# A change to a kernel

A Trainium2 kernel in raw Bass. Each change is traced through the code before it is run; then its result is given, and at the end why.

## The inputs

From the reference program:

~~~python
D_MODEL = 1024
BATCH = 1
SEQ = 256
DEPTH = 2
N_BRANCH = 5
BRANCH_W = D_MODEL // 4
HG_HEADS = 4
HG_DK = BRANCH_W // HG_HEADS
HG_CHUNK = 64
CONF_K = 31
SC_K = 3
AT_HEADS = 4
AT_KV_HEADS = 2
AT_HD = BRANCH_W // AT_HEADS
AT_BLOCK = 128
AT_WINDOW = 128
REL_BUCKETS = 32
REL_MAX_DIST = 128
MEM_LEN = 256
MEM_HEADS = 4
MEM_HD = BRANCH_W // MEM_HEADS
EPS = 1e-6
IN_COLS = (
    BRANCH_W, BRANCH_W, BRANCH_W, BRANCH_W, BRANCH_W,
    BRANCH_W, BRANCH_W, BRANCH_W,
    BRANCH_W, BRANCH_W, BRANCH_W, BRANCH_W,
    BRANCH_W, AT_KV_HEADS * AT_HD, AT_KV_HEADS * AT_HD, BRANCH_W,
    BRANCH_W, BRANCH_W,
)
IN_WIDTH = sum(IN_COLS)
F32 = jnp.float32
HEAD_DIM = 64
ROPE_THETA = 10000.0
Q_BLOCK = 128
LN_EPS = 1e-5
NSA_HEADS = 8
NSA_KV_HEADS = 2
NSA_GROUP = NSA_HEADS // NSA_KV_HEADS
CMP_BLOCK = 32
CMP_STRIDE = 16
CMP_HIDDEN = 2 * HEAD_DIM
SLC_BLOCK = 64
SLC_TOPN = 16
WINDOW = 512
FORCE_BONUS = 1.0e4
MOBA_HEADS = 8
MOBA_BLOCK = 256
MOBA_TOPK = 3
SB_HEADS = 16
def setup_inputs(seed=0):
    out = dict(first_inputs(seed))
    for name, value in second_inputs(seed + 1).items():
        if name != "x":
            out[name + "_2"] = value
    return out
def setup_inputs(seed=0):
    import zlib
    import numpy as np
    out = dict(_drawn_inputs(seed))
    spreads = {}
    factors = {'conf_ln_b': 4.198,
     'attn_sink': 50.099,
     'mem_norm': 4.721,
     'nsa_cmp_pos_k_2': 64.0,
     'nsa_cmp_pos_v_2': 42.163,
     'moe_b_grp_2': 21.747,
     'moe_b_rt_2': 25.899,
     'hg_lb_logits': 2.794,
     'conf_dw_b': 4.245,
     'conf_ln_g': 3.189,
     'hg_onorm': 2.695,
     'rel_bias': 3.022}
    for name, (base, spread) in spreads.items():
        noise = np.random.default_rng([zlib.crc32(name.encode()), seed]).standard_normal(out[name].shape)
        drawn = base * np.exp(spread * noise) if base else spread * noise
        out[name] = jnp.asarray(drawn.astype(out[name].dtype))
    for name, factor in factors.items():
        out[name] = (out[name] * factor).astype(out[name].dtype)
    return out
~~~

## The kernel

This version passes the check below. Parts that the changes do not touch are left out, as marked.

~~~python
import math
from contextlib import ExitStack
import numpy as np
import concourse.bass as bass
from concourse import mybir
F32 = mybir.dt.float32
F32R = mybir.dt.float32r
I32 = mybir.dt.int32
U32 = mybir.dt.uint32
ALU = mybir.AluOpType
ACT = mybir.ActivationFunctionType
AX_X = mybir.AxisListType.X
P = 128
# ... lines 14 to 17 left out
CW = 256
GSLOTS = 8
# ... lines 20 to 36 left out
def nth(seen, signal):
    seen[signal.name] = seen.get(signal.name, 0) + 1
    return seen[signal.name]
def build(nc, io, out_dram, stop=None):
    x_d, mem_d = io["x"], io["mem"]
    DEPTH, D = io["norm_pre"].shape
    S = x_d.shape[1]
    M = mem_d.shape[1]
    W = io["conf_ln_g"].shape[1]
# ... lines 46 to 49 left out
    T, KT, CT = S // P, D // P, W // P
    HD = 64
    HEADS = W // HD
    NCH = D // CW
# ... lines 54 to 57 left out
    with ctx:
        sb = lambda name, shape, dt=F32: ctx.enter_context(nc.sbuf_tensor(name, shape, dt))
# ... lines 60 to 64 left out
        memT = sb("memT", [P, KT, M])
        MT = sb("MT", [P, KT, S])
# ... lines 67 to 70 left out
        HV = sb("HV", [P, T, W])
# ... lines 72 to 81 left out
        meanW = sb("meanW", [P, P])
# ... lines 83 to 85 left out
        lbs = sb("lbs", [P, 4, 8])
# ... lines 87 to 92 left out
        E2 = work[:, 0:1024].rearrange("p (a n) -> p a n", a=2)
        SC = work[:, 1024:3072].rearrange("p (h q n) -> p h q n", h=HEADS, q=4)
        KL = [work[:, 3072:3584], proj[:, 10, :]]
        QL = [work[:, 3584:4096], proj[:, 11, :]]
        gates = big[:, :].rearrange("p (g n) -> p g n", g=GSLOTS)
        XM = work[:, 2048:4096].rearrange("p (t d) -> p t d", t=T)
        hq, kf, kb, af, ab, bx, convc, sbb, aq, mq = (proj[:, i, :] for i in range(10))
        akd, mk = gain[:, 1, 0:512], gain[:, 1, 512:1024]
# ... lines 101 to 112 left out
        banks = [ctx.enter_context(nc.psum_tensor(f"bank{i}", [P, 512], F32)) for i in range(8)]
# ... lines 114 to 171 left out
        consts_made, rstd_ready, normed, memL_ready, tanh_ready, fe_ready, lnf_ready = map(
            sem, ("consts_made", "rstd_ready", "normed", "memL_ready", "tanh_ready", "fe_ready", "lnf_ready"))
        level_diff, level_exp, level_ops, h_rstd, y_ready, conv_ready = map(
            sem, ("level_diff", "level_exp", "level_ops", "h_rstd", "y_ready", "conv_ready"))
# ... lines 176 to 178 left out
        cf_sq, cf_rstd, cf_n, cf_e, lb_exp, lb_in = map(
            sem, ("cf_sq", "cf_rstd", "cf_n", "cf_e", "lb_exp", "lb_in"))
# ... lines 181 to 190 left out
        ve_done, se_done, pool_done = map(sem, ("ve_done", "se_done", "pool_done"))
        uses = [0] * 8
        held = set()
        items = {}
        turn = [0]
        def open_bank(pe, key, hold=False):
            b = turn[0]
            while b in held:
                b = (b + 1) % 8
            turn[0] = (b + 1) % 8
            if uses[b]:
                pe.wait_ge(emptied[b], uses[b])
            uses[b] += 1
            items[key] = (b, uses[b])
            if hold:
                held.add(b)
            return banks[b]
        def fills(key):
            held.discard(items[key][0])
            splits_by[key] = len(splits)
            return filled[items[key][0]], 1
        def filled_at(key):
            return filled[items[key][0]], items[key][1]
        def empties(key):
            return emptied[items[key][0]], 1
        def emptied_at(key):
            return emptied[items[key][0]], items[key][1]
        def own(signal):
            made[signal.name] = made.get(signal.name, 0) + 1
            return made[signal.name]
# ... lines 221 to 242 left out
        for l in range(DEPTH):
            for name, n in (("npre", KT // CT), ("nmem", KT // CT), ("dw", CONF_K), ("dwb", 1), ("lng", 1), ("lnb", 1),
# ... lines 245 to 249 left out
        def pcol(name, j, r=0):
            return PC[:, j, PROWS[name] + r:PROWS[name] + r + 1]
        rel_d = nc.dram_tensor("rel_spread", (AT_HEADS, P, 512), F32, kind="Internal")
        block = ctx.enter_context(nc.Block())
# ... lines 254 to 261 stand in the diff
        GATE_SEQ = [(n, j) for n in ORDER for j in range(NCH)]
# ... lines 263 to 269 stand in the diff
        comb = rt[:, 0:2 * N_EXP].rearrange("p (t e) -> p t e", t=T)
        def out_key(i):
            kind, h = SOFT[i]
# ... lines 273 to 278 left out
        def _(eng):
            pe = {}
            mm = nc.tensor.matmul
# ... lines 282 to 284 left out
            def transposes(tag, src, first=None, second=None):
                open_ = [open_bank(eng, (tag, i), hold=True) for i in range(KT // 2)]
                for t in range(T):
                    if (first, second)[t] is not None:
                        eng.wait_ge((first, second)[t], nth(pe, (first, second)[t]))
                    for i in range(KT // 2):
# ... lines 291 to 293 left out
                        if t == T - 1:
                            last.then_inc(*fills((tag, i)))
                for i in range(KT // 2):
                    eng.wait_ge(*emptied_at((tag, i)))
            def columns(key, parts, token_major=False, width=CW):
# ... lines 299 to 311 left out
                last.then_inc(*fills(key))
            def memory_columns(key, parts, token_major):
# ... lines 314 to 320 left out
                last.then_inc(*fills(key))
# ... lines 322 to 327 left out
            last.then_inc(*fills("params"))
            for l in range(DEPTH):
                transposes(("hT", l), XN, half_normed, normed)
                def project(key):
                    w_in, w_kv, c0 = io["w_in"][l], io["w_mem_kv"][l], AKV * W
                    if key == "mk":
                        eng.wait_ge(memL_ready, nth(pe, memL_ready))
# ... lines 335 to 343 left out
                def gate(g):
                    n, j = GATE_SEQ[g]
                    columns(("gate", l, g), [rows8(io["w_gate"][l, n], j * CW, CW)])
                def level(i):
                    eng.wait_ge(level_ops, nth(pe, level_ops))
                    K_, Q_ = KL[i % 2], QL[i % 2]
                    for par in range(2):
# ... lines 351 to 362 left out
                        last.then_inc(*fills(("lev", l, i, par)))
                def att_qk(i):
                    kind, h = ("mem", i) if i < HEADS else ("win", i - HEADS)
                    if i == 0:
                        eng.wait_ge(*emptied_at(("mk", l)))
                        eng.wait_ge(*emptied_at(("mq", l)))
                    if i == HEADS:
                        eng.wait_ge(*emptied_at(("aq", l)))
                        eng.wait_ge(*emptied_at(("ak", l)))
# ... lines 372 to 376 left out
                    for t in range(T):
                        last = mm(ps[:, t * S:(t + 1) * S], q_[r0:r0 + HD, ct * S + t * P:ct * S + (t + 1) * P],
                                  k_[r0:r0 + HD, kt * S:(kt + 1) * S], start=True, stop=True)
                    last.then_inc(*fills(key))
                def att_transpose(i):
                    eng.wait_ge(probs_ready, nth(pe, probs_ready))
                    key = ("pt", l, i)
                    ps = open_bank(eng, key)
# ... lines 385 to 388 left out
                    last.then_inc(*fills(key))
                def att_pv(i):
                    h = i % HEADS
                    key = ("pv", l, i // HEADS)
                    ps = open_bank(eng, key, hold=True) if h == 0 else banks[items[key][0]]
                    if i == 0:
                        eng.wait_ge(*emptied_at(("mv", l)))
                    if i == HEADS:
                        eng.wait_ge(*emptied_at(("av", l)))
                    eng.wait_ge(*emptied_at(("pt", l, i)))
                    r0, ct = (h % 2) * HD, h // 2
                    for s in range(T):
                        v_ = MV[:, s, h * HD:(h + 1) * HD] if i < HEADS else \
                            AV[:, s, (h // 2) * HD:(h // 2 + 1) * HD]
                        last = mm(ps[r0:r0 + HD, ct * S:(ct + 1) * S], v_, PT[:, i % 2, s, :],
# ... lines 404 to 410 stand in the diff
                    transposes("memT", XM)
                for key in PRE:
                    project(key)
                for i in range(len(LEVELS)):
                    level(i)
                    for key in FILL[i]:
                        project(key)
                for par in range(2):
                    eng.wait_ge(*emptied_at(("lev", l, len(LEVELS) - 1, par)))
                eng.wait_ge(*emptied_at(("hi", l)))
                key = ("ho", l)
                ps = open_bank(eng, key)
                for h in range(HEADS):
                    r0, ct = (h % 2) * HD, h // 2
                    for s in range(T):
                        rhs = SC[:, head_slot(h), 1:4:2, :] if s == 0 else SC[:, head_slot(h), 0:3:2, :]
                        last = mm(ps[r0:r0 + HD, ct * S:(ct + 1) * S], HV[:, s, h * HD:(h + 1) * HD], rhs,
                                  start=s == 0, stop=s == T - 1)
                last.then_inc(*fills(key))
                if l == 0:
                    eng.wait_ge(rel_loaded, 32)
                    eng.wait_ge(consts_made, nth(pe, consts_made))
                    for h in range(AT_HEADS):
                        ps = open_bank(eng, ("rel", h))
                        mm(ps[:, :], relrow[0:REL_BUCKETS + 1, h:h + 1].to_broadcast([REL_BUCKETS + 1, P]), reltab,
                           start=True, stop=True).then_inc(*fills(("rel", h)))
                for i in range(ASTEPS):
                    if i < 2 * HEADS:
                        att_qk(i)
                    if i < GSLOTS:
                        gate(i)
                    if i == 1:
                        eng.wait_ge(*emptied_at(("ho", l)))
                        key = ("hms", l)
                        ps = open_bank(eng, key)
                        mm(ps[:, :], mean64, KL[0], start=True, stop=True).then_inc(*fills(key))
                    if 1 <= i < 2 * HEADS + 1:
# ... lines 448 to 459 stand in the diff
                        eng.wait_ge(*emptied_at(("pv", l, (BR_MEM, BR_AT).index(n))))
                    else:
                        eng.wait_ge(y_ready, nth(pe, y_ready))
                    b = l * NBR + g // NCH
                    eng.wait_ge(branch_loaded[b % 2], 16 * (b // 2 + 1))
                    wb = wb_slots[b % 2].rearrange("p (k n) -> p k n", k=CT)
                    for j in range(NCH):
                        key = ("br", l, g)
                        ps = open_bank(eng, key)
                        for m in range(2):
                            for k in range(CT):
                                last = mm(ps[:, m * S:(m + 1) * S], wb[:, k, (2 * j + m) * P:(2 * j + m + 1) * P],
                                          YT[:, n, k, :], start=k == 0, stop=k == CT - 1)
                        last.then_inc(*fills(key))
# ... lines 474 to 487 stand in the diff
                    columns(("out", l, j), [rows8(io["w_out"][l], j * CW, CW)], True)
            if stop == "block1":
# ... lines 490 to 496 left out
            def turned(i):
                eng.wait_ge(*emptied_at(("rope", i)))
                ps = open_bank(eng, ("rot", i))
                mm(ps[:, :], rot, raw[i % 2], start=True, stop=True).then_inc(*fills(("rot", i)))
# ... lines 501 to 510 left out
            def compress(c):
# ... lines 512 to 527 left out
                last.then_inc(*fills(("cmp", c)))
            def second_layer(c):
                eng.wait_ge(gelu_done, nth(pe, gelu_done))
                if c == 0:
                    ps = open_bank(eng, "kcc")
                    mm(ps[:, 0:KV * NC_], w2k, gk[:, 0:KV * NC_], start=True, stop=True).then_inc(*fills("kcc"))
                else:
# ... lines 535 to 537 left out
                    last.then_inc(*fills("vcc"))
# ... lines 539 to 552 left out
            for par in range(2):
# ... lines 554 to 561 left out
                last.then_inc(*fills(("cl", par)))
            def full_qk(i):
# ... lines 564 to 574 left out
                last.then_inc(*fills(("fq", i)))
# ... lines 576 to 750 left out
        def _(eng):
# ... lines 752 to 769 left out
            for l in range(DEPTH):
# ... lines 771 to 773 left out
                for b, n in enumerate(ORDER):
                    if b < 2:
                        eng.wait_ge(*filled_at(("ho", l)))
                    else:
                        eng.wait_ge(*filled_at(("br", l, NCH * (b - 1) - 1)))
# ... lines 779 to 805 left out
        def _(eng):
            ac = {}
# ... lines 808 to 813 left out
            def rms_stats(src, dst, n, signal, eps=0, at=0, halves_=(None, None)):
                q, ln, r = (small[:, at + 2 * i:at + 2 * i + 2] for i in range(3))
                for t in range(T):
                    if halves_[t] is not None:
                        eng.wait_ge(halves_[t], nth(ac, halves_[t]))
                    act(dst[:, t, :], src[:, t, :], ACT.Square, accum_out=q[:, t:t + 1]).then_inc(se_done, 1)
                    eng.wait_ge(se_done, own(se_done))
                act(ln, q, ACT.Ln, scale=1.0 / n, bias=cst[:, eps:eps + 1]).then_inc(se_done, 1)
                eng.wait_ge(se_done, own(se_done))
                act(r, ln, ACT.Exp, scale=-0.5).then_inc(signal, 1)
                eng.wait_ge(signal, own(signal))
            def copy_out(key, dst, width=512, scale=1.0, part=P):
                eng.wait_ge(*filled_at(key))
                ps = banks[items[key][0]]
                act(dst, ps[0:part, 0:width], ACT.Copy, scale=scale).then_inc(*empties(key))
            def tanh_out(key, dst, then):
                eng.wait_ge(*filled_at(key))
                ps = banks[items[key][0]]
                act(dst, ps[:, :], ACT.Tanh, scale=0.5).then_inc(then, 1)
                eng.wait_ge(then, own(then))
            def gained(tag, name, l):
                for i in range(KT // 2):
                    eng.wait_ge(*filled_at((tag, i)))
                    ps = banks[items[(tag, i)][0]]
                    for k in range(2):
                        kk = 2 * i + k
                        ins = act(hH[:, kk, :], ps[:, k * S:(k + 1) * S], ACT.Copy,
                                  scale=pcol((name, l), kk % CT, kk // CT))
# ... lines 842 to 845 left out
            eng.wait_ge(consts_made, nth(ac, consts_made))
            tiles = lambda a: a.rearrange("p (t a) s -> p t (a s)", t=T)
            for l in range(DEPTH):
                if l == 0:
                    eng.dma_start(XM, mem_d.rearrange("b (t p) d -> p (b t) d", p=P)).then_inc(m_loaded, 16)
                rms_stats(X, tiles(MT[:, :, :]), D, rstd_ready, halves_=(x_half, x_ready) if l else (None, None))
                if l == 0:
                    eng.wait_ge(*filled_at("params"))
                    ps = banks[items["params"][0]]
                    act(PC[:, :, 0:n_rows], ps[:, 0:CT * P].rearrange("p (j r) -> p j r", j=CT)[:, :, 0:n_rows],
                        ACT.Copy).then_inc(*empties("params"))
                    eng.wait_ge(*emptied_at("params"))
                    eng.wait_ge(m_loaded, 16)
# ... lines 859 to 865 stand in the diff
                    act(E2[:, d_, :], ps[:, :], ACT.Tanh, scale=0.5).then_inc(*empties((key, l)))
                if l == 0:
# ... lines 868 to 883 stand in the diff
                ins.then_inc(memL_ready, 1)
                eng.wait_ge(memL_ready, own(memL_ready))
                flat3 = lambda a: a.rearrange("p t n -> p (t n)")
                def projected(key):
                    if key in ("cz", "sz", "mz", "az", "hz"):
                        n = dict(cz=BR_CF, sz=BR_SC, mz=BR_MEM, az=BR_AT, hz=BR_HG)[key]
                        tanh_out((key, l), flat3(YT[:, n]), tanh_ready)
                    elif key == "cb":
                        eng.wait_ge(*filled_at((key, l)))
                        ps = banks[items[(key, l)][0]]
                        act(convc, ps[:, :], ACT.Tanh, scale=0.5).then_inc(*empties((key, l)))
                    elif key == "av":
                        eng.wait_ge(*filled_at((key, l)))
                        ps = banks[items[(key, l)][0]]
                        act(AV[:, :, :], ps[:, :].rearrange("p (t n) -> p t n", t=T)[:, :, 0:2 * HD],
                            ACT.Copy).then_inc(*empties((key, l)))
                    elif key not in ("ca", "sv"):
                        dst = dict(sc=sct, sb=sbb, mq=mq, mk=mk, mv=flat3(MV[:, :, :]), aq=aq, ak=akd)[key]
                        copy_out((key, l), dst, scale=HD ** -0.5 if key in ("mq", "aq") else 1.0)
                def gate(g):
                    n = l * len(GATE_SEQ) + g
                    if n >= GSLOTS:
                        m = n - GSLOTS
                        eng.wait_ge(*emptied_at(("br", m // len(GATE_SEQ), m % len(GATE_SEQ))))
                    if n == 0:
                        eng.wait_ge(rel_stored, 16)
                    eng.wait_ge(*filled_at(("gate", l, g)))
                    ps = banks[items[("gate", l, g)][0]]
                    act(gates[:, n % GSLOTS, :], ps[:, :], ACT.Tanh, scale=0.5).then_inc(*empties(("gate", l, g)))
                for key in PRE:
                    projected(key)
                for i in range(len(LEVELS)):
                    if LEVELS[i]:
                        eng.wait_ge(level_diff, nth(ac, level_diff))
                        act(E2[:, :, :], E2[:, :, :], ACT.Abs).then_inc(se_done, 1)
                        eng.wait_ge(se_done, own(se_done))
                        act(E2[:, :, :], E2[:, :, :], ACT.Exp, scale=-1.0).then_inc(level_exp, 1)
                        eng.wait_ge(level_exp, own(level_exp))
                    if i:
                        for key in FILL[i - 1]:
                            projected(key)
                for key in FILL[len(LEVELS) - 1]:
                    projected(key)
                eng.wait_ge(*filled_at(("ho", l)))
                ps = banks[items[("ho", l)][0]]
                act(KL[1], ps[:, :], ACT.Copy).then_inc(se_done, 1)
                eng.wait_ge(se_done, own(se_done))
                act(KL[0], ps[:, :], ACT.Square).then_inc(*empties(("ho", l)))
                if l == 0:
                    for h in range(AT_HEADS):
                        copy_out(("rel", h), relwide[:, h, :])
                    eng.wait_ge(sink_loaded, 16)
                for i in range(ASTEPS):
                    if i < 2 * HEADS:
                        eng.wait_ge(max_ready, nth(ac, max_ready))
# ... lines 939 to 946 left out
                    if i < GSLOTS:
                        gate(i)
                    if i == 1:
# ... lines 950 to 952 left out
                        act(KL[0], ps[:, :], ACT.Ln, bias=cst[:, 0:1]).then_inc(*empties(("hms", l)))
                        eng.wait_ge(*emptied_at(("hms", l)))
                        act(KL[0], KL[0], ACT.Exp, scale=-0.5).then_inc(h_rstd, 1)
# ... lines 956 to 965 stand in the diff
                ps = banks[items[("cvar", l)][0]]
                act(QL[0][:, 0:S], ps[:, 0:S], ACT.Ln, bias=cst[:, 0:1]).then_inc(*empties(("cvar", l)))
                eng.wait_ge(*emptied_at(("cvar", l)))
                act(QL[0][:, 0:S], QL[0][:, 0:S], ACT.Exp, scale=-0.5).then_inc(cf_rstd, 1)
                eng.wait_ge(cf_rstd, own(cf_rstd))
# ... lines 971 to 977 stand in the diff
                scrap = flat2(PT[:, 0])
                for j in range(NCH):
# ... lines 980 to 984 left out
                for t in range(T):
                    act(scrap[:, 0:NCH], q8[:, t, :], ACT.Copy, accum_out=small[:, t:t + 1]).then_inc(se_done, 1)
                    eng.wait_ge(se_done, own(se_done))
                act(small[:, 2:4], small[:, 0:2], ACT.Ln, scale=1.0 / D, bias=cst[:, 0:1]).then_inc(se_done, 1)
                eng.wait_ge(se_done, own(se_done))
                act(rstd, small[:, 2:4], ACT.Exp, scale=-0.5).then_inc(rstd_ready, 1)
# ... lines 991 to 993 left out
            def ln_rsqrt():
                load_table(LN_EXP)
                eng.wait_ge(ln_var, nth(ac, ln_var))
                act(stat[:, 8:10], stat[:, 5:8:2], ACT.Ln, bias=cst[:, 2:3]).then_inc(se_done, 1)
                eng.wait_ge(se_done, own(se_done))
                act(stat[:, 10:12], stat[:, 8:10], ACT.Exp, scale=-0.5).then_inc(ln_rstd, 1)
                eng.wait_ge(ln_rstd, own(ln_rstd))
            def plain(tag):
                for i in range(KT // 2):
                    eng.wait_ge(*filled_at((tag, i)))
                    ps = banks[items[(tag, i)][0]]
                    act(flat2(hH[:, 2 * i:2 * i + 2, :]), ps[:, :], ACT.Copy).then_inc(high_ready, 1)
                    eng.wait_ge(high_ready, own(high_ready))
            eng.wait_ge(x_ready, nth(ac, x_ready))
            plain(("xT", 0))
            eng.wait_ge(pads_made, nth(ac, pads_made))
            eng.wait_ge(trig_arg, nth(ac, trig_arg))
            act(sin, ang, ACT.Sin).then_inc(se_done, 1)
            eng.wait_ge(se_done, own(se_done))
            act(cos, ang, ACT.Sin, scale=0.5).then_inc(trig_done, 1)
# ... lines 1014 to 1017 left out
            act(v2(VVc)[0:HD], v2(ps[:, :])[0:HD], ACT.Copy).then_inc(se_done, 1)
            eng.wait_ge(se_done, own(se_done))
            act(v2(VVc)[HD:P, :, 0:S - 1], v2(ps[:, :])[HD:P, :, 1:S], ACT.Copy).then_inc(*empties("vc"))
# ... lines 1021 to 1023 left out
            act(GA, ps[:, :].rearrange("p (t n) -> p t n", t=T)[:, :, 0:3 * NSA_H], ACT.Tanh, scale=0.5).then_inc(*empties("ga"))
            def compressed(c):
                eng.wait_ge(*filled_at(("cmp", c)))
                ps = banks[items[("cmp", c)][0]]
                act(cmpb[:, c:c + 1], ps[:, 32:33], ACT.Copy).then_inc(gelu_bias, 1)
                eng.wait_ge(gelu_bias, own(gelu_bias))
                eng.wait_ge(gelu_arg, nth(ac, gelu_arg))
                act(gt[:, 0:30], gt[:, 0:30], ACT.Tanh, scale=0.7978845608028654).then_inc(gelu_tanh, 1)
                eng.wait_ge(gelu_tanh, own(gelu_tanh))
            def spread_values():
# ... lines 1034 to 1041 left out
                ins.then_inc(*empties("vcc"))
            for i in range(9):
                if i >= 2:
                    eng.wait_ge(roped, nth(ac, roped))
# ... lines 1046 to 1052 left out
            for c in range(2):
                eng.wait_ge(*filled_at(("vm", c)))
                ps = banks[items[("vm", c)][0]]
                act(VM[:, :, c * CW:(c + 1) * CW], ps[:, :].rearrange("p (t n) -> p t n", t=T), ACT.Copy).then_inc(*empties(("vm", c)))
            def soft_exps(i):
                eng.wait_ge(max_ready, nth(ac, max_ready))
# ... lines 1059 to 1065 left out
                ins.then_inc(*empties(("fq", i)))
# ... lines 1067 to 1125 left out
            for i in range(SB_H + 3):
# ... lines 1127 to 1131 left out
                if i < SB_H:
# ... lines 1133 to 1138 left out
                    act(sp, sp, ACT.Ln, bias=cst[:, 1:2]).then_inc(sp_ln, 1)
# ... lines 1140 to 1146 left out
        def _(eng):
            ve = {}
            v = nc.vector
            tt, ts, stt = v.tensor_tensor, v.tensor_scalar, v.scalar_tensor_tensor
            def split_for(key, ahead=1):
                upto = min(len(splits), (splits_by[key] if key else 0) + ahead)
                for n in range(done_splits[0], upto):
                    _, _, _, width = chunks[splits[n]]
                    cut = lambda a: a.rearrange("p (k n) -> p k n", k=KT)[:, :, 0:width] if width < CW else a
                    raw_w, high, low = cut(ring[:, splits[n] % RING, :]), cut(wH[:, n % 2, :]), cut(wL[:, n % 2, :])
                    eng.wait_ge(*landed_at(splits[n]))
                    if n >= 2:
                        eng.wait_ge(*done_at(chunks[splits[n - 2]][1]))
                    v.tensor_copy(high, raw_w).then_inc(ve_done, 1)
                    eng.wait_ge(ve_done, own(ve_done))
                    tt(low, raw_w, high, ALU.subtract).then_inc(split_ready, 1)
                done_splits[0] = max(done_splits[0], upto)
            def low_parts(tag, name=None, l=0):
                for i in range(KT // 2):
# ... lines 1166 to 1174 left out
                    ins.then_inc(*empties((tag, i)))
            def split_tile(dst_h, dst_l, src, signal):
                v.tensor_copy(dst_h, src).then_inc(ve_done, 1)
                eng.wait_ge(ve_done, own(ve_done))
                tt(dst_l, src, dst_h, ALU.subtract).then_inc(signal, 1)
# ... lines 1180 to 1188 left out
            def sigmoid_of(e):
                ts(e, e, 0.5, 0.5, ALU.mult, ALU.add).then_inc(ve_done, 1)
                eng.wait_ge(ve_done, own(ve_done))
            def silu_bank(key, dst):
# ... lines 1193 to 1197 left out
                stt(dst, dst, 1.0, ps[:, :], ALU.add, ALU.mult).then_inc(*empties(key))
# ... lines 1199 to 1206 left out
            q4 = lambda i, l: lbs[:, i, 4 * l:4 * l + 4].rearrange("p (j d) -> p j d", j=CT)
            tt(q4(2, 0), lg[0], lg[1], ALU.max).then_inc(ve_done, 1)
            eng.wait_ge(ve_done, own(ve_done))
            tt(q4(0, 0), lg[0], q4(2, 0), ALU.subtract).then_inc(ve_done, 1)
            eng.wait_ge(ve_done, own(ve_done))
            tt(q4(0, 1), lg[1], q4(2, 0), ALU.subtract).then_inc(lb_in, 1)
            eng.wait_ge(lb_in, own(lb_in))
            split_for(("hb", 0))
# ... lines 1215 to 1223 left out
            tt(q4(1, 0), q4(0, 0), q4(0, 0), ALU.subtract).then_inc(ve_done, 1)
            eng.wait_ge(ve_done, own(ve_done))
            tt(q4(1, 1), q4(0, 0), q4(0, 1), ALU.add).then_inc(ve_done, 1)
            eng.wait_ge(ve_done, own(ve_done))
            tt(q4(1, 1), q4(1, 1), q4(0, 0), ALU.subtract).then_inc(ve_done, 1)
# ... lines 1229 to 1234 stand in the diff
            normalise(XM, XM, mrstd, (None, m_normed))
            eng.wait_ge(early_loaded, 16)
            for l in range(DEPTH):
                if l:
                    eng.wait_ge(rstd_ready, nth(ve, rstd_ready))
                    normalise(X, XN, rstd, (half_normed, normed))
                    low_parts(("hT", l), "npre", l)
                for d_, (key, k_, a_) in enumerate((("hf", kf, af), ("hb", kb, ab))):
# ... lines 1243 to 1256 stand in the diff
                        s = slice(j * S, (j + 1) * S)
                        v.tensor_tensor_scan(a_[:, s], ones_row, E2[:, d_, s], 0.0, ALU.mult, ALU.add)\
                            .then_inc(ve_done, 1)
                        eng.wait_ge(ve_done, own(ve_done))
                tt(bx, ab, E2[:, 1, :], ALU.subtract).then_inc(ve_done, 1)
                eng.wait_ge(ve_done, own(ve_done))
                split_for(("hq", l))
                eng.wait_ge(*emptied_at(("hq", l)))
                if l == 0:
                    for i in range(KT // 2):
                        eng.wait_ge(*emptied_at(("memT", i)))
                tiles3 = lambda a: a.rearrange("p (c n) -> p c n", c=CT)
                def projected(key):
                    if key == "cb":
                        split_for((key, l))
                        eng.wait_ge(*emptied_at((key, l)))
                        sigmoid_of(convc)
                    elif key == "ca":
                        split_for((key, l))
                        eng.wait_ge(*filled_at((key, l)))
                        ps = banks[items[(key, l)][0]]
                        tt(convs[:, :, CONF_K // 2:CONF_K // 2 + S], tiles3(ps[:, :]), tiles3(convc),
                           ALU.mult).then_inc(*empties((key, l)))
                        split_for((key, l))
                        eng.wait_ge(*emptied_at((key, l)))
                    elif key == "sv":
                        split_for(("sc", l))
                        eng.wait_ge(*emptied_at(("sc", l)))
                        split_for((key, l))
                        eng.wait_ge(*filled_at((key, l)))
                        ps = banks[items[(key, l)][0]]
                        tt(scw[:, :, 1:1 + S], tiles3(ps[:, :]), tiles3(sct), ALU.mult).then_inc(*empties((key, l)))
                        split_for((key, l))
                        eng.wait_ge(*emptied_at((key, l)))
                    elif key in ("cz", "sz", "mz", "az", "hz"):
                        n = dict(cz=BR_CF, sz=BR_SC, mz=BR_MEM, az=BR_AT, hz=BR_HG)[key]
                        silu_bank((key, l), flat(YT[:, n]))
                    if key == "sz":
                        for j in range(CT):
                            y = sct[:, j * S:(j + 1) * S]
                            ts(y, scw[:, j, 0:S], pcol(("scw", l), j, 0), None, ALU.mult).then_inc(ve_done, 1)
                            eng.wait_ge(ve_done, own(ve_done))
                            for k in range(1, SC_K):
                                stt(y, scw[:, j, k:k + S], pcol(("scw", l), j, k), y, ALU.mult, ALU.add)\
                                    .then_inc(ve_done, 1)
                                eng.wait_ge(ve_done, own(ve_done))
                        split_for(("sb", l))
                        eng.wait_ge(*emptied_at(("sb", l)))
                        stt(sct, sct, 0.5, sbb, ALU.mult, ALU.mult).then_inc(ve_done, 1)
                        eng.wait_ge(ve_done, own(ve_done))
                        y = flat(YT[:, BR_SC])
                        split_for(("sz", l))
                        eng.wait_ge(*emptied_at(("sz", l)))
                        tt(y, y, sct, ALU.mult).then_inc(y_ready, 1)
                        eng.wait_ge(y_ready, own(y_ready))
                def taps(step):
                    for j, k in TAPS[step * PER_STEP:(step + 1) * PER_STEP]:
                        c = convc[:, j * S:(j + 1) * S]
                        u = convs[:, j, k:k + S]
                        w = pcol(("dw", l), j, k)
                        if k == 0:
                            ins = ts(c, u, w, pcol(("dwb", l), j), ALU.mult, ALU.add)
                        else:
                            ins = stt(c, u, w, c, ALU.mult, ALU.add)
                        done = conv_ready if (j, k) == TAPS[-1] else ve_done
                        ins.then_inc(done, 1)
                        eng.wait_ge(done, own(done))
                def level_prepare(i):
                    h = LEVELS[i]
                    K_, Q_ = KL[i % 2], QL[i % 2]
                    if h == 0:
                        v.tensor_copy(Q_, hq).then_inc(ve_done, 1)
# ... lines 1329 to 1345 left out
                    lo, hi = slice(0, h), slice(h, 2 * h)
# ... lines 1347 to 1349 left out
                    tt(blk(K_)[:, :, hi], blk(kb)[:, :, hi], e1[:, :, hi], ALU.mult).then_inc(ve_done, 1)
                    eng.wait_ge(ve_done, own(ve_done))
                    tt(blk(Q_)[:, :, hi], blk(hq)[:, :, hi], e0[:, :, hi], ALU.mult).then_inc(ve_done, 1)
                    eng.wait_ge(ve_done, own(ve_done))
                    tt(blk(Q_)[:, :, lo], blk(hq)[:, :, lo], e1[:, :, lo], ALU.mult).then_inc(level_ops, 1)
                    eng.wait_ge(level_ops, own(level_ops))
                def level_scores(i):
                    h = LEVELS[i]
                    for par in range(2):
# ... lines 1359 to 1371 left out
                        ins.then_inc(*empties(("lev", l, i, par)))
                        split_for(("lev", l, i, par))
                        eng.wait_ge(*emptied_at(("lev", l, i, par)))
                def softmax_front(i):
# ... lines 1376 to 1382 left out
                    if i < HEADS:
                        v.tensor_copy(flat(Lx), ps[:, :]).then_inc(*empties(("qk", l, i)))
                    else:
                        tt(Lx, ps[:, :].rearrange("p (t n) -> p t n", t=T), relb[:, i - HEADS], ALU.add).then_inc(*empties(("qk", l, i)))
# ... lines 1387 to 1390 left out
                    if i >= HEADS:
                        k = l * AT_HEADS + i - HEADS
                        ts(mx[:, 0:T], mx[:, 0:T], sinkb[:, k:k + 1], None, ALU.max).then_inc(ve_done, 1)
                        eng.wait_ge(ve_done, own(ve_done))
                    ts(negm[:, 0:T], mx[:, 0:T], -1.0, None, ALU.mult).then_inc(max_ready, 1)
                    eng.wait_ge(max_ready, own(max_ready))
                def softmax_back(i):
                    split_for(("gate", l, min(i, GSLOTS - 1)))
# ... lines 1399 to 1404 left out
                    for t in range(T):
                        ins = ts(L[:, i % 2, t, :], L[:, i % 2, t, :], rden[:, t:t + 1], None, ALU.mult)
                    ins.then_inc(probs_ready, 1)
                    eng.wait_ge(probs_ready, own(probs_ready))
                for i in range(len(LEVELS)):
                    level_prepare(i)
                    if i == 0:
# ... lines 1412 to 1418 stand in the diff
                level_scores(len(LEVELS) - 1)
                for key in FILL[len(LEVELS) - 1]:
                    projected(key)
                for i in range(ASTEPS):
                    if i < 2 * HEADS:
                        if l == 0 and i == HEADS:
# ... lines 1425 to 1431 stand in the diff
                        split_for(("gate", l, 1))
                        eng.wait_ge(h_rstd, nth(ve, h_rstd))
                        stt(KL[1], KL[1], pcol(("onorm", l), 0), KL[0], ALU.mult, ALU.mult).then_inc(ve_done, 1)
# ... lines 1435 to 1438 left out
                    if i in (HEADS + 1, 2 * HEADS + 1):
                        a = i // HEADS - 1
                        y = flat(YT[:, (BR_MEM, BR_AT)[a]])
                        split_for(("pv", l, a))
                        eng.wait_ge(*filled_at(("pv", l, a)))
                        ps = banks[items[("pv", l, a)][0]]
# ... lines 1445 to 1458 stand in the diff
                    tt(cc, cc, QL[0][:, 0:S].unsqueeze(1).to_broadcast([P, CT, S]), ALU.mult).then_inc(ve_done, 1)
                    eng.wait_ge(ve_done, own(ve_done))
                    for j in range(CT):
                        ins = ts(convc[:, j * S:(j + 1) * S], convc[:, j * S:(j + 1) * S], pcol(("lng", l), j),
                                 pcol(("lnb", l), j), ALU.mult, ALU.add)
# ... lines 1464 to 1466 left out
                    stt(QL[0], QL[0], 1.0, convc, ALU.add, ALU.mult).then_inc(ve_done, 1)
                    eng.wait_ge(ve_done, own(ve_done))
                    y = flat(YT[:, BR_CF])
                    stt(y, QL[0], 0.25, y, ALU.mult, ALU.mult).then_inc(y_ready, 1)
# ... lines 1471 to 1477 stand in the diff
                    split_for(("br", l, g))
                    eng.wait_ge(*filled_at(("br", l, g)))
                    ps = banks[items[("br", l, g)][0]]
                    gs = gates[:, (l * len(GATE_SEQ) + g) % GSLOTS, :]
                    dst = flat(MT[:, 2 * j:2 * j + 2, :])
                    first = n == ORDER[0]
                    stt(dst if first else tmp, gs, 1.0, ps[:, :], ALU.add, ALU.mult).then_inc(*empties(("br", l, g)))
# ... lines 1485 to 1489 left out
                    if n == ORDER[-1]:
                        split_tile(flat(hH[:, 2 * j:2 * j + 2, :]), flat(hL[:, 2 * j:2 * j + 2, :]), dst, merged)
                for j in range(NCH):
# ... lines 1493 to 1495 left out
                    ts(XN[:, :, j * CW:(j + 1) * CW], ps[:, :].rearrange("p (t n) -> p t n", t=T),
                                0.5, None, ALU.mult).then_inc(*empties(("out", l, j)))
# ... lines 1498 to 1509 left out
            def layer_norm(sources, n):
                for key, t0, t1, c0, c1 in sources:
# ... lines 1512 to 1516 left out
                    stt(b, a, ALPHA, src, ALU.mult, ALU.add).then_inc(*empties(key))
# ... lines 1518 to 1532 left out
                for t in range(T):
                    stt(XN[:, t, :], XN[:, t, :], stat[:, 4 + 2 * t:5 + 2 * t], gain[:, 0, :],
                        ALU.subtract, ALU.mult).then_inc(ve_done, 1)
# ... lines 1536 to 1547 left out
            ts(ang, ang, invf, None, ALU.mult).then_inc(ve_done, 1)
            eng.wait_ge(ve_done, own(ve_done))
            ts(angn, ang, 1.0 / (2 * math.pi), 12582912.0, ALU.mult, ALU.add).then_inc(ve_done, 1)
            eng.wait_ge(ve_done, own(ve_done))
            ts(angn, angn, -12582912.0, None, ALU.add).then_inc(ve_done, 1)
# ... lines 1553 to 1559 left out
            ts(ang, ang, 3.1415925, -3.1415925, ALU.min, ALU.max).then_inc(trig_arg, 1)
# ... lines 1561 to 1564 left out
            ts(cos, cos, -2.0, 1.0, ALU.mult, ALU.add).then_inc(ve_done, 1)
# ... lines 1566 to 1845 left out
    for b, lo, hi in t5_segments(N_BUCKETS, P):
# ... lines 1847 to 1856 left out
def packed(inputs):
    arrays = {name: np.ascontiguousarray(inputs[name]) for name in _INS}
    D, W = arrays["x"].shape[2], arrays["conf_ln_g"].shape[1]
# ... lines 1860 to 1874 left out
    HD, S, n_exp = arrays["hg_onorm"].shape[1], arrays["x"].shape[1], arrays["moe_w_gate_2"].shape[1]
# ... lines 1876 to 1890 left out
~~~

## The check

Each version is built for the chip and then run in the instruction-level simulator with its race detector on. The run must end, and the outputs must be finite and agree with the reference within bounds. A version can fail by a data race, a semaphore race, a deadlock, NaN or inf, wrong values, a read of memory that it has not written, or a refusal by the build. The simulator fills memory that was never written with NaN and refuses most reads of bytes that still belong to an earlier tile. The race detector takes semaphore waits and drains, with what follows from them, as order. Queue order serves between TensorE's matmuls and transposes, except in the row-tile case below; on another engine it does not order a compute instruction's write after an earlier compute instruction's read, whatever the distance. It also counts as data races, when nothing orders them, two engines on one PSUM bank and 32-partition quadrant, reads included; two matmuls from different row tiles of one tiling mode into one bank and quadrant; and two Pool instructions in which different Q7 cores both read or both write the same 16 partitions, the cores being counted from each operand's start partition. A wait on an engine's compute instruction covers its earlier compute instructions. Most reads of SBUF or PSUM bytes last written under another tensor's name are refused, padding included.

## Change 1, to the kernel above

~~~diff
--- before.py
+++ after.py
@@ -254,8 +254,8 @@
         AKV = 13
         BR_HG, BR_CF, BR_SC, BR_AT, BR_MEM = range(5)
         ORDER = (BR_SC, BR_HG, BR_MEM, BR_AT, BR_CF)
-        PRE = ("cb", "ca")
-        FILL = (("cz", "sc"), ("sv", "sb"), ("sz", "mq"), ("mk", "mv"), ("mz", "aq"), ("ak",), ("av",), ("az",),
+        PRE = ("cb", "ca", "cz")
+        FILL = (("sc",), ("sv", "sb"), ("sz", "mq"), ("mk", "mv"), ("mz", "aq"), ("ak",), ("av",), ("az",),
                 ("hz",))
         COL = dict(hq=0, hf=1, hb=2, hi=3, hz=4, ca=5, cb=6, cz=7, sb=8, sc=9, sv=10, sz=11, aq=12, az=14, mq=15,
                    mz=16)
@@ -263,7 +263,8 @@
         LEVELS = [128, 64, 32, 16, 8, 4, 2, 1, 0]
         ASTEPS = 2 * HEADS + 2
         TAPS = [(j, k) for j in range(CT) for k in range(CONF_K)]
-        PER_STEP = -(-len(TAPS) // (len(LEVELS) - 1 + ASTEPS - 1))
+        PER_STEP = 4
+        MEAN_AT, VAR_AT, CONF_AT = 6, 9, 11
         head_slot = lambda h: h // 2 + 2 * (h % 2)
         SOFT = [(kind, 2 * a + b) for a in range(NSA_H // 2) for b in range(2) for kind in ("slc", "win")]
         SOFT += [("moba", h) for h in range(MOBA_H)]
@@ -404,7 +405,7 @@
                                   start=s == 0, stop=s == T - 1)
                     if h == HEADS - 1:
                         last.then_inc(*fills(key))
-                for key in ("hq", "hf", "hb", "hi"):
+                for key in ("hf", "hb", "hq", "hi"):
                     project(key)
                 if l == 0:
                     eng.wait_ge(m_normed, nth(pe, m_normed))
@@ -448,12 +449,6 @@
                         att_transpose(i - 1)
                     if 2 <= i < 2 * HEADS + 2:
                         att_pv(i - 2)
-                eng.wait_ge(conv_ready, nth(pe, conv_ready))
-                key = ("cmean", l)
-                ps = open_bank(eng, key)
-                for j in range(CT):
-                    last = mm(ps[:, 0:S], meanW[:, :], convc[:, j * S:(j + 1) * S], start=j == 0, stop=j == CT - 1)
-                last.then_inc(*fills(key))
                 g = 0
                 for n in ORDER:
                     if n in (BR_MEM, BR_AT):
@@ -474,14 +469,21 @@
                         g += 1
                         if g + GSLOTS - 1 < len(GATE_SEQ):
                             gate(g + GSLOTS - 1)
-                    if n == ORDER[0]:
-                        eng.wait_ge(cf_sq, nth(pe, cf_sq))
-                        key = ("cvar", l)
-                        ps = open_bank(eng, key)
-                        for j in range(CT):
-                            last = mm(ps[:, 0:S], meanW[:, :], QL[0][:, j * S:(j + 1) * S], start=j == 0,
-                                      stop=j == CT - 1)
-                        last.then_inc(*fills(key))
+                        if g == MEAN_AT:
+                            eng.wait_ge(conv_ready, nth(pe, conv_ready))
+                            key = ("cmean", l)
+                            ps = open_bank(eng, key)
+                            for j in range(CT):
+                                last = mm(ps[:, 0:S], meanW[:, :], convc[:, j * S:(j + 1) * S], start=j == 0, stop=j == CT - 1)
+                            last.then_inc(*fills(key))
+                        if g == VAR_AT:
+                            eng.wait_ge(cf_sq, nth(pe, cf_sq))
+                            key = ("cvar", l)
+                            ps = open_bank(eng, key)
+                            for j in range(CT):
+                                last = mm(ps[:, 0:S], meanW[:, :], QL[0][:, j * S:(j + 1) * S], start=j == 0,
+                                          stop=j == CT - 1)
+                            last.then_inc(*fills(key))
                 for j in range(NCH):
                     eng.wait_ge(merged, nth(pe, merged))
                 for j in range(NCH):
@@ -859,7 +861,6 @@
                     rms_stats(XM, tiles(MT[:, :, :]), D, m_rstd, 0, 6)
                 load_table(EXP_TANH)
                 gained(("hT", l), "npre", l)
-                copy_out(("hq", l), hq)
                 for d_, key in enumerate(("hf", "hb")):
                     eng.wait_ge(*filled_at((key, l)))
                     ps = banks[items[(key, l)][0]]
@@ -868,16 +869,15 @@
                     eng.wait_ge(lb_in, nth(ac, lb_in))
                     act(lbs[:, 1, :], lbs[:, 0, :], ACT.Exp).then_inc(lb_exp, 1)
                     eng.wait_ge(lb_exp, own(lb_exp))
+                for d_, a_ in enumerate((af, ab)):
+                    eng.wait_ge(fe_ready, nth(ac, fe_ready))
+                    act(E2[:, d_, :], E2[:, d_, :], ACT.Ln).then_inc(lnf_ready, 1)
+                    eng.wait_ge(lnf_ready, own(lnf_ready))
+                copy_out(("hq", l), hq)
                 copy_out(("hi", l), HV[:, :, :].rearrange("p t n -> p (t n)"))
                 if l == 0:
                     for i in range(KT // 2):
                         copy_out(("memT", i), memT[:, 2 * i:2 * i + 2, :].rearrange("p k s -> p (k s)"))
-                for d_, a_ in enumerate((af, ab)):
-                    eng.wait_ge(fe_ready, nth(ac, fe_ready))
-                    act(E2[:, d_, :], E2[:, d_, :], ACT.Ln).then_inc(lnf_ready, 1)
-                    eng.wait_ge(lnf_ready, own(lnf_ready))
-                if l == 0:
-                    for i in range(KT // 2):
                         eng.wait_ge(*emptied_at(("memT", i)))
                 for k in range(KT):
                     ins = act(MT[:, k, :], memT[:, k, :], ACT.Copy, scale=pcol(("nmem", l), k % CT, k // CT))
@@ -956,10 +956,12 @@
                         eng.wait_ge(h_rstd, own(h_rstd))
                     if 1 <= i < 2 * HEADS + 1:
                         copy_out(("pt", l, i - 1), PT[:, (i - 1) % 2].rearrange("p s n -> p (s n)"))
+                for g in range(GSLOTS, GSLOTS + MEAN_AT):
+                    gate(g)
                 eng.wait_ge(*emptied_at(("cmean", l)))
                 act(QL[0], convc, ACT.Square).then_inc(cf_sq, 1)
                 eng.wait_ge(cf_sq, own(cf_sq))
-                for g in range(GSLOTS, GSLOTS + NCH):
+                for g in range(GSLOTS + MEAN_AT, GSLOTS + VAR_AT):
                     gate(g)
                 load_table(LN_EXP)
                 eng.wait_ge(*filled_at(("cvar", l)))
@@ -971,7 +973,7 @@
                 eng.wait_ge(cf_n, nth(ac, cf_n))
                 act(QL[0], convc, ACT.Tanh, scale=0.5).then_inc(cf_e, 1)
                 eng.wait_ge(cf_e, own(cf_e))
-                for g in range(GSLOTS + NCH, len(GATE_SEQ)):
+                for g in range(GSLOTS + VAR_AT, len(GATE_SEQ)):
                     gate(g)
                 load_table(LN_EXP)
                 q8 = stat[:, 0:T * NCH].rearrange("p (t j) -> p t j", t=T)
@@ -1229,6 +1231,10 @@
             eng.wait_ge(ve_done, own(ve_done))
             ts(lbs[:, 2, :], lbs[:, 1, :], -1.0, 1.0, ALU.mult, ALU.add).then_inc(ve_done, 1)
             eng.wait_ge(ve_done, own(ve_done))
+            ts(lbs[:, 2, :], lbs[:, 2, :], 0.5, None, ALU.mult).then_inc(ve_done, 1)
+            eng.wait_ge(ve_done, own(ve_done))
+            tt(lbs[:, 1, :], lbs[:, 1, :], lbs[:, 2, :], ALU.add).then_inc(ve_done, 1)
+            eng.wait_ge(ve_done, own(ve_done))
             LB = lambda i, l, j, d_: lbs[:, i, 4 * l + 2 * j + d_:4 * l + 2 * j + d_ + 1]
             eng.wait_ge(m_loaded, 16)
             eng.wait_ge(m_rstd, nth(ve, m_rstd))
@@ -1243,14 +1249,12 @@
                     e = E2[:, d_, :]
                     split_for((key, l))
                     eng.wait_ge(*emptied_at((key, l)))
-                    sigmoid_of(e)
                     for j in range(CT):
                         ts(e[:, j * S:(j + 1) * S], e[:, j * S:(j + 1) * S], LB(2, l, j, d_), LB(1, l, j, d_),
                            ALU.mult, ALU.add).then_inc(ve_done, 1)
                         eng.wait_ge(ve_done, own(ve_done))
                     ts(k_, e, -1.0, 1.0, ALU.mult, ALU.add).then_inc(fe_ready, 1)
                     eng.wait_ge(fe_ready, own(fe_ready))
-                split_for(("hi", l))
                 for d_, a_ in enumerate((af, ab)):
                     eng.wait_ge(lnf_ready, nth(ve, lnf_ready))
                     for j in range(CT):
@@ -1412,7 +1416,6 @@
                         for key in PRE:
                             projected(key)
                     else:
-                        taps(i - 1)
                         level_scores(i - 1)
                         for key in FILL[i - 1]:
                             projected(key)
@@ -1425,7 +1428,7 @@
                             eng.wait_ge(bias_loaded, 16 * T)
                             eng.wait_ge(sink_loaded, 16)
                         softmax_front(i)
-                    taps(len(LEVELS) - 1 + i)
+                    taps(i)
                     if i < 2 * HEADS:
                         softmax_back(i)
                     if i == 2:
@@ -1445,14 +1448,15 @@
                         stt(y, y, 0.5, ps[:, :], ALU.mult, ALU.mult).then_inc(*empties(("pv", l, a)))
                         split_for(("pv", l, a))
                         eng.wait_ge(*emptied_at(("pv", l, a)))
-                split_for(("cmean", l))
-                eng.wait_ge(*filled_at(("cmean", l)))
-                ps = banks[items[("cmean", l)][0]]
                 cc = tiles3(convc)
-                tt(cc, cc, ps[:, 0:S].unsqueeze(1).to_broadcast([P, CT, S]), ALU.subtract)\
-                    .then_inc(*empties(("cmean", l)))
-                split_for(("cmean", l))
-                eng.wait_ge(*emptied_at(("cmean", l)))
+                def conformer_centre():
+                    split_for(("cmean", l))
+                    eng.wait_ge(*filled_at(("cmean", l)))
+                    ps = banks[items[("cmean", l)][0]]
+                    tt(cc, cc, ps[:, 0:S].unsqueeze(1).to_broadcast([P, CT, S]), ALU.subtract)\
+                        .then_inc(*empties(("cmean", l)))
+                    split_for(("cmean", l))
+                    eng.wait_ge(*emptied_at(("cmean", l)))
                 def conformer_end():
                     split_for(("cvar", l))
                     eng.wait_ge(cf_rstd, nth(ve, cf_rstd))
@@ -1471,7 +1475,11 @@
                     eng.wait_ge(y_ready, own(y_ready))
                 tmp = flat(L[:, 0])
                 for g, (n, j) in enumerate(GATE_SEQ):
-                    if g == NCH:
+                    if ASTEPS + g < -(-len(TAPS) // PER_STEP):
+                        taps(ASTEPS + g)
+                    if g == MEAN_AT + 1:
+                        conformer_centre()
+                    if g == CONF_AT:
                         conformer_end()
                     split_for(("gate", l, g))
                     eng.wait_ge(*emptied_at(("gate", l, g)))
~~~

### Trace

**Step 1. Hunks in diff order.**
- 254: `cz` moves from `FILL[0]` to `PRE`.
- 263: `PER_STEP = 4`; `MEAN_AT, VAR_AT, CONF_AT = 6, 9, 11`.
- 404: the PE projects hf, hb, hq, hi.
- 448/474: the `cmean` matmuls move into the branch loop and the `cvar` matmuls to a later place in it (banks, `conv_ready`, `cf_sq`).
- 859/868: on ScalarE both Ln passes on E2 come before the copies of hq, hi and memT; the memT waits join the copy loop.
- 956/971: gates 8..13, 14..16 and 17..19 are placed around Square and the cvar work.
- 1229: `lbs` rows 2 and 1 are folded.
- 1243: `sigmoid_of(e)` and `split_for(("hi", l))` are removed.
- 1412/1425: taps leave the levels; `taps(i)` runs in attention.
- 1445/1471: `conformer_centre` becomes a function; the remaining taps, the centre and the end run inside the branch loop.

**Step 2. Gate arithmetic.** Before: s = 0.5t + 0.5, then f = (1−lb)s + lb. Now row 2 is A = 0.5(1−lb) and row 1 is lb + A, so f = A·t + A + lb, which is the same. Each new op is followed by `eng.wait_ge(ve_done, own(ve_done))`, so the in-place row 2 write precedes its read by the add. At t = −1 the result is fl(lb+A) − A, which is not negative. Layer 0 has lb = 0 from `q4(1, 0)`, giving exactly 0.5t + 0.5. The values hold within rounding.

**Step 3. Tap counts.** CT = 2, so there are 62 taps and ceil(62/4) = 16 steps. Attention does steps 0..9 (taps 0..39). In the branch loop `ASTEPS + g < 16` holds for g = 0..5, steps 10..15; step 15 has taps 60 and 61, and the last increments `conv_ready`. All taps run once, each waited on. `convc` is overwritten at k = 0 only after `ca` used it: PRE finishes in the levels, with a wait on `emptied_at((key, l))`.

Could `convs` be clobbered while it lives longer? Printed SBUF writes in the branch loop before g = 6 go to MT, L[:,0], convc, wH, wL, gates and wb slots. The wb loads of b < 2 already started at `filled_at(("ho", l))`, while taps ran before this change. Its allocation line is left out; nothing printed overlaps it.

**Step 4. Branch-loop deadlock.** PE bank sequence: br0, g8, br1, g9, br2, g10, br3, g11, br4, g12, br5, g13, cmean, br6, g14, br7, g15, br8, g16, cvar, br9, g17, br10, g18, br11, g19, br12. Each entry waits for the one eight places earlier.
- cmean waits for br4 emptied and for `conv_ready`; VectorE produces the latter at g = 5 before touching br5. No cycle.
- VectorE empties br6, then reaches the centre at g = 7; cmean was issued before br6.
- ScalarE does g8..g13 first; g13 needs br5, emptied at g = 5. Then it waits on cmean, does Square, and runs g14..g16. g16 needs br8, emptied at g = 8, which needs gate 8.
- cvar needs g13 emptied and `cf_sq`; br9 needs cmean; br10 needs g14; br11 needs g15; br12 needs g16. All of these precede `conformer_end` at g = 11.
- `conformer_end` needs `cf_rstd`, hence cvar, issued after br8. g17..g19 need br9..br11; br11 is emptied after the end, and gate 17 is not read before g = 17.

Weight splits: `split_for(("br", l, g))` covers gate g+7 plus one. Gate 16 is split at g = 8, gate 17 at g = 9, before their use. The loop advances.

**Step 5. Races there.** Square reads convc after the centre subtract, through `emptied_at(("cmean", l))`. PE reads QL[0] after `cf_sq`; ScalarE overwrites QL[0][:,0:S] only after `filled_at(("cvar", l))`. VectorE next writes convc after `cf_rstd`, which follows Square. `y_ready` counts are still SC 1, HG 2, CF 3, in PE's order. The bank counters serialise readers and writers. No fault.

**Step 6. hf, hb, hq, hi.** At start, `split_for(("hb", 0))` covered hq, hf, hb, hi; now hf, hb, hq, whose third split waits for hf's matmul. That is less than before. ScalarE's tanh of hf and hb and `lb_exp` need only those two. `fe_ready` rises after E2 is transformed; Ln follows; `lnf_ready` feeds the scans. Then `split_for(("hq", l))` covers hi as its one ahead, before VectorE waits on hq. ScalarE copies hq, then hi, then memT; each memT copy is followed by its own wait, before `act(MT[:, k, :], memT...)`. HV at layer 1 was last read by ho, whose fill ScalarE awaited. This part closes.

**Step 7. cz in PRE.** ScalarE runs PRE before `level_diff` of level 0, and now it must see cz filled. VectorE reaches its own PRE only after `level_prepare(0)`, which depends on `level_exp`. So cb, ca and cz must be split before that wait. The printed calls stop at hi: hf 0, hb 1, hq 2, hi 3. Who splits 4, 5 and 6? The middle of `level_prepare` is left out.

Evidence on those lines comes from old level 5: ScalarE performs FILL[3] = ("mk", "mv") before `level_exp` 5. VectorE's `projected` has no branch for mk or mv, and `split_for(("lev", l, 3, par))` reaches only mq plus one. If memory columns use the same split ring, mv must have been split inside unseen lines before `level_exp` 5, most naturally in `level_prepare`. A split there at level 0 that reaches ca with its one ahead, or PRE's last key, covers cz. The splits themselves can proceed: cz waits on cb's matmul, and the banks are free (hq's bank is emptied before).

The exact key is unseen, so this remains the open risk; printed lines neither close it nor prove a cycle.

**Step 8. Other FILL effects.** FILL[0] is now only sc. `projected("sc")` on VectorE does nothing, but the lev 0 split plus one reaches sc. `tanh_ready` still counts cz first on both engines. YT[:, BR_CF] at layer 1 is written long after layer 0's last br. Closed.

**Step 9. Weighing.** Arithmetic, tap counts, bank rotation and the moved conformer waits all hold. The riskiest new access is Square's write of QL[0] amid branches, closed by `eng.wait_ge(*emptied_at(("cmean", l)))`. The remaining danger is a hang at cz in PRE, resting on the unseen split inside `level_prepare`; the old level 5 argues that such a split exists. The forecast is a pass, with deadlock as the alternative.

Verdict before the run: it passes the check (chance of passing: 69 in 100).

### Result

The version deadlocked.

~~~text
DeadlockException: Deadlock detected!
simulate(): machine quiescent with 11 timeline(s) still parked — deadlock:
  Core 0: DVE waits for ACT, ACT waits for PE, PE waits for DVE.
  Core 0: DVE is stuck at I-13712 (TensorTensor, kernel.py:1352): level_exp (Sem136) is 0 and must be >= 1. ACT I-12380 (Activation, kernel.py:920) would add 1, but comes 4 instructions after I-12373, where ACT is stuck; 15 more instructions would add to it.
  Core 0: ACT is stuck at I-12373 (Activation, kernel.py:894): bank5_filled (Sem105) is 1 and must be >= 2. PE I-349 (Matmult, kernel.py:311) would add 1, but comes 48 instructions after I-301, where PE is stuck; 57 more instructions would add to it.
  Core 0: PE is stuck at I-301 (EventSemaphore, just before kernel.py:311): split_ready (Sem179) is 4 and must be >= 5. DVE I-13724 (TensorTensor, kernel.py:1164) would add 1, but comes 6 instructions after I-13712, where DVE is stuck; 209 more instructions would add to it.
  Core 0: SP is stuck at I-11765 (DMACopy, kernel.py:74
~~~

## Trying a fix

Step 7 asked who splits positions 4 to 6 but trusted an unseen split. The message shows that none comes in time, and already at cb. `split_ready` stands at 4: hf, hb, hq, hi. PE needs the fifth, cb's; ACT, at line 894 in `projected("cb")`, waits for that matmul; VectorE's fifth split comes behind its `level_exp` wait, and ACT raises `level_exp` only after PRE. The deleted `split_for(("hi", l))` had split hi plus one ahead, cb; `split_for(("hq", l))` now stops at 4. With cz in PRE, ScalarE also needs cz, and PE projects ca before it, so restoring that line would leave cz short. Splits five, six and seven must all precede `level_prepare(0)`. `split_for(("ca", l))` there reaches six plus one. The SP line is cut.

~~~diff
--- before.py
+++ after.py
@@ -1270,4 +1270,5 @@
                     for i in range(KT // 2):
                         eng.wait_ge(*emptied_at(("memT", i)))
+                split_for(("ca", l))
                 tiles3 = lambda a: a.rearrange("p (c n) -> p c n", c=CT)
                 def projected(key):
~~~

The cb and ca splits wait for the hq and hi matmuls, and cz's for cb's. After the `memT` waits nothing in front of cb's matmul needs VectorE, so ScalarE gets cb and cz and raises `level_exp`. The lev 0 split then reaches sc. The new wait for cb cannot close a cycle in either layer, since the banks of ca and cz are emptied earlier. The remaining risk is a later fault in the longer life of `convs`, whose placement is left out. Chance of passing: 85 in 100.

The patched version passed the check.

The pass confirms the cure: `split_for(("ca", l))` makes three splits in time, and the whole change stays. The patched version was not run on a chip. The forecast's "nothing in front of cb's matmul needs VectorE" is too strong, since that matmul waits for VectorE's own split. VectorE now waits for the matmuls of hi and cb before `level_prepare(0)`. The three splits had only to precede the `level_exp` wait inside that function, not the whole of it. The forecast also gave the wrong banks as its reason: the wait for cb's matmul turns on cb's own bank, which was hf's in layer 0 and the first hT bank in layer 1, both emptied earlier. That each key projected through `columns` takes one split rests on left-out lines of `columns`; the count of 4 and the pass agree with it. The safety of the longer-lived `convs` rests on this pass.

## Why change 1 failed

A split that another engine's progress needs must come before its maker waits for a signal that depends on that progress. `split_for` takes its reach from `splits_by[key]` plus one ahead, so projection order is part of the rule. One key beyond hi was once enough, because ScalarE's `projected` does nothing for `ca`. The semaphore waits are in the program, and the Trainium skill's debugging page lists unsatisfiable waits as a cause of hangs, so a chip would hang too.

The trace in hindsight. Step 7 came to the right place, asked "Who splits 4, 5 and 6?", and then let an imagined split in `level_prepare` answer it. Its support was conditional: "If memory columns use the same split ring". But `memory_columns` is a separate function, and that premise was never established.

Step 1 listed the removal of `split_for(("hi", l))`, and step 6 counted only as far as hi and then declared "This part closes". No step asked what the deleted line had covered.

Step 9 also put the danger at `cz` alone, although step 7 had listed `cb` among the splits needed; the run stopped earlier. It also repeated that the old level 5 argues for such a split, and forecast a pass on that.

Step 4 miscounted once: in its own bank sequence the entry eight places before cmean is br2, not br4. Its conclusion stands, because `conv_ready` comes only after br4 is emptied.

To carry over. When a change deletes a call that prepares work ahead, reorders the items, or moves a consumer before a signal, count which item each remaining call reaches. Compare that with every item that must be consumed before the signal for which the preparing engine next waits can be raised.
